# A change to a kernel

A Trainium2 kernel in Tile. Each change is traced through the code before it is run; then its result is given, and at the end why.

## The inputs

From the reference program:

~~~python
D_MODEL = 2048
BATCH = 1
SEQ = 256
DEPTH = 1
CHUNK = 64
N_MIXERS = 4
D_FF = 4 * D_MODEL
NORM_EPS = 1e-6
RET_HEADS = 8
RET_DK = D_MODEL // RET_HEADS
RET_DV = 2 * D_MODEL // RET_HEADS
RET_IN = 2 * RET_HEADS * RET_DK + 2 * RET_HEADS * RET_DV
ROPE_BASE = 10000.0
GDN_HEADS = 16
GDN_DK = D_MODEL // GDN_HEADS
GDN_DV = D_MODEL // GDN_HEADS
GDN_QKV = GDN_HEADS * (2 * GDN_DK + GDN_DV)
GDN_IN = GDN_QKV + GDN_HEADS * GDN_DV + 2 * GDN_HEADS
CONV_WIDTH = 4
GLA_HEADS = 4
GLA_DK = D_MODEL // 2 // GLA_HEADS
GLA_DV = D_MODEL // GLA_HEADS
GLA_GATE_RANK = 16
GLA_TAU = 16.0
GLA_IN = 2 * GLA_HEADS * GLA_DK + 2 * GLA_HEADS * GLA_DV + GLA_GATE_RANK
LRU_WIDTH = D_MODEL
LRU_BLOCKS = 16
LRU_BLOCK = LRU_WIDTH // LRU_BLOCKS
LRU_C = 8.0
kernel_name = "interleaved_hybrid_chunk_causal_encoder"
F32 = jnp.float32
~~~

The reference program's inputs, by name, type and shape:

~~~text
x: float32 [1, 256, 2048]
norm1: float32 [1, 2048]
norm2: float32 [1, 2048]
final_norm: float32 [2048]
ret_w_in: float32 [1, 2048, 12288]
ret_gn_gain: float32 [1, 8, 512]
ret_w_out: float32 [1, 4096, 2048]
gdn_w_in: float32 [0, 2048, 8224]
gdn_conv_w: float32 [0, 4, 6144]
gdn_a_log: float32 [0, 16]
gdn_dt_bias: float32 [0, 16]
gdn_norm_gain: float32 [0, 128]
gdn_w_out: float32 [0, 2048, 2048]
gla_w_in: float32 [0, 2048, 6160]
gla_w_gate_up: float32 [0, 16, 1024]
gla_gate_bias: float32 [0, 1024]
gla_norm_gain: float32 [0, 4, 512]
gla_w_out: float32 [0, 2048, 2048]
lru_w_in: float32 [0, 2048, 4096]
lru_conv_w: float32 [0, 4, 2048]
lru_conv_b: float32 [0, 2048]
lru_w_rgate: float32 [0, 16, 128, 128]
lru_b_rgate: float32 [0, 16, 128]
lru_w_igate: float32 [0, 16, 128, 128]
lru_b_igate: float32 [0, 16, 128]
lru_lambda: float32 [0, 2048]
lru_w_out: float32 [0, 2048, 2048]
mlp_w_up: float32 [1, 2048, 8192]
mlp_w_down: float32 [1, 8192, 2048]
~~~

## The kernel

This version passes the check below.

~~~python
from contextlib import ExitStack
import numpy as np
import concourse.bass as bass
import concourse.tile as tile
from concourse import mybir
from concourse._compat import with_exitstack
F32 = mybir.dt.float32
F32R = mybir.dt.float32r
AF = mybir.ActivationFunctionType
ALU = mybir.AluOpType
PSUM = bass.MemoryType.PSUM
P = 128
T = 256
D = 2048
KT = D // P
H = 8
DK = 256
DV = 512
VT = H * DV // P
FF = 8192
CHUNK = 64
EPS = 1e-6
NB = T // P
@with_exitstack
def trunk_kernel(ctx: ExitStack, tc: tile.TileContext, io, out):
    nc = tc.nc
    cp = ctx.enter_context(tc.tile_pool(name="cp", bufs=1))
    wp = ctx.enter_context(tc.tile_pool(name="wp", bufs=3))
    ps = ctx.enter_context(tc.tile_pool(name="ps", bufs=8, space=PSUM))
    def bank(name):
        return ps.tile([P, 512], F32, tag="bank", name=name)
    def load_block(src, rows, cols):
        raw = wp.tile([P, 2048], F32, tag="raw", name="raw", bufs=3)
        nc.sync.dma_start(raw, src)
        parts = []
        for s in range(2):
            wh = wp.tile([P, 1024], F32R, tag="wh", name="wh", bufs=4)
            wl = wp.tile([P, 1024], F32R, tag="wl", name="wl", bufs=4)
            r = raw[:, s * 1024 : (s + 1) * 1024]
            nc.scalar.copy(wh, r)
            nc.vector.tensor_sub(wl, r, wh.bitcast(F32))
            for k in range(rows // 2):
                sl = slice(k * cols, (k + 1) * cols)
                parts.append((wh[:, sl], wl[:, sl]))
        return parts
    def proj_cols(src, xs, accs, fillers=()):
        for g in range(KT // 4):
            parts = load_block(src[g], 4, 512)
            for j, (wh, wl) in enumerate(parts):
                kt = 4 * g + j
                for o, acc in enumerate(accs):
                    c = slice(o * P, (o + 1) * P)
                    nc.tensor.matmul(acc[:, :T], wh[:, c], xs[:, kt, 0, :], start=(kt == 0), stop=False)
                    nc.tensor.matmul(acc[:, :T], wh[:, c], xs[:, kt, 1, :], start=False, stop=False)
                    nc.tensor.matmul(acc[:, :T], wl[:, c], xs[:, kt, 0, :], start=False, stop=(kt == KT - 1))
            for f in [f for at, f in fillers if at == g]:
                f()
    def proj_rows(blocks, per, xs, accs, nk, fillers=()):
        nc_ = len(accs[0])
        kt = 0
        for g, src in enumerate(blocks):
            parts = load_block(src, per, 2048 // per)
            for wh, wl in parts:
                for b in range(NB):
                    t = slice(b * P, (b + 1) * P)
                    for c in range(nc_):
                        n = slice(c * 512, (c + 1) * 512)
                        nc.tensor.matmul(accs[b][c], xs[:, kt, 0, t], wh[:, n], start=(kt == 0), stop=False)
                        nc.tensor.matmul(accs[b][c], xs[:, kt, 0, t], wl[:, n], start=False, stop=False)
                    for c in range(nc_):
                        n = slice(c * 512, (c + 1) * 512)
                        nc.tensor.matmul(accs[b][c], xs[:, kt, 1, t], wh[:, n], start=False, stop=(kt == nk - 1))
                kt += 1
            for f in [f for at, f in fillers if at == g]:
                f()
    xs = cp.tile([P, KT, 2, T], F32R, tag="xs", name="xs")
    ys = cp.tile([P, VT, 2, T], F32R, tag="ys", name="ys")
    norm1 = cp.tile([P, KT], F32, name="norm1")
    norm2 = cp.tile([P, KT], F32, name="norm2")
    gain = cp.tile([P, VT], F32, name="gain")
    ident = cp.tile([P, P], F32, name="ident")
    ones = cp.tile([P, P], F32, name="ones")
    nc.scalar.dma_start(norm1, io["norm1"])
    nc.vector.memset(ones, 1.0)
    mhalf = cp.tile([P, 1], F32, name="mhalf")
    nc.vector.memset(mhalf, -0.5)
    def rsqrt(r, v):
        nc.gpsimd.tensor_tensor(r, v, mhalf, op=ALU.pow)
    def split_scaled(dst, src, scale):
        nc.scalar.activation(dst[:, 0, :], src, AF.Copy, scale=scale)
        nc.vector.scalar_tensor_tensor(
            dst[:, 1, :], src, scale, dst[:, 0, :].bitcast(F32), op0=ALU.mult, op1=ALU.subtract
        )
    with tc.tile_pool(name="ap", bufs=1) as ap:
        sq = ap.tile([P, 4, T], F32, name="sq")
        sqs = ap.tile([P, T], F32, name="sqs")
        for g in range(4):
            xr = wp.tile([P, 2048], F32, tag="raw", name="xr", bufs=3)
            xr = xr[:, :1024]
            nc.sync.dma_start(xr, io["xT"][:, 4 * g : 4 * g + 4].rearrange("p k t -> p (k t)"))
            for j in range(4):
                split_scaled(xs[:, 4 * g + j], xr[:, j * T : (j + 1) * T], norm1[:, 4 * g + j : 4 * g + j + 1])
            nc.gpsimd.tensor_tensor(sq.rearrange("p k t -> p (k t)"), xr, xr, op=ALU.mult)
            for j in range(4):
                if g == 0 and j == 0:
                    nc.gpsimd.tensor_copy(sqs, sq[:, 0])
                else:
                    nc.gpsimd.tensor_add(sqs, sqs, sq[:, j])
        nc.scalar.dma_start(ident, io["ident"])
        nc.scalar.dma_start(gain, io["gain"])
        nc.scalar.dma_start(norm2, io["norm2"])
        cosr = ap.tile([P, T], F32, name="cosr")
        sinr = ap.tile([P, T], F32, name="sinr")
        dec = ap.tile([P, H, T], F32, name="dec")
        nc.scalar.dma_start(cosr, io["cos"])
        nc.scalar.dma_start(sinr, io["sin"])
        nc.scalar.dma_start(dec, io["dec"])
        rs = ap.tile([P, NB], F32, name="rs")
        ms = ap.tile([P, NB], F32, name="ms")
        rsrow = ap.tile([P, T], F32, name="rsrow")
        dg = ap.tile([P, NB, P], F32, name="dg")
        def first_norm():
            pss = bank("pss")
            for b in range(NB):
                nc.tensor.matmul(pss[:, b : b + 1], sqs[:, b * P : (b + 1) * P], ones[:, 0:1], start=True, stop=True)
            nc.vector.tensor_scalar(ms, pss[:, :NB], 1.0 / D, EPS, op0=ALU.mult, op1=ALU.add)
            for b in range(NB):
                rsqrt(rs[:, b : b + 1], ms[:, b : b + 1])
                nc.vector.tensor_scalar_mul(dg[:, b], ident, rs[:, b : b + 1])
            psr = bank("psr")
            for b in range(NB):
                nc.tensor.matmul(psr[:, b * P : (b + 1) * P], ones, dg[:, b], start=True, stop=True)
            nc.vector.tensor_copy(rsrow, psr[:, :T])
            nc.vector.tensor_mul(cosr, cosr, rsrow)
            nc.vector.tensor_mul(sinr, sinr, rsrow)
        st = {}
        def gates(h, fillers):
            acc = [[bank("acc_g")] for _ in range(NB)]
            proj_rows(io["w_g"][h], 4, xs, acc, KT, fillers)
            sg = ap.tile([P, NB, DV], F32, tag="sg", name="sg")
            for b in range(NB):
                nc.scalar.activation(sg[:, b], acc[b][0], AF.Silu, scale=rs[:, b : b + 1])
            st["sg"] = sg
        def queries(h, fillers):
            acc = [bank("acc_qk") for _ in range(4)]
            proj_cols(io["w_qk"][h], xs, acc, fillers)
            qk = ap.tile([P, 2, 2, T], F32, tag="qk", name="qk")
            for i in range(2):
                a1, a2 = acc[2 * i][:, :T], acc[2 * i + 1][:, :T]
                t = [ap.tile([P, T], F32, tag="rot", name="rot", bufs=4) for _ in range(4)]
                nc.vector.tensor_mul(t[0], a1, cosr)
                nc.vector.tensor_mul(t[1], a2, sinr)
                nc.vector.tensor_mul(t[2], a1, sinr)
                nc.vector.tensor_mul(t[3], a2, cosr)
                nc.vector.tensor_sub(qk[:, i, 0], t[0], t[1])
                nc.vector.tensor_add(qk[:, i, 1], t[2], t[3])
            st["qk"] = qk
        def values(h, fillers):
            acc = [[bank("acc_v")] for _ in range(NB)]
            proj_rows(io["w_v"][h], 4, xs, acc, KT, fillers)
            v = ap.tile([P, NB, 2, DV], F32R, tag="v", name="v")
            for b in range(NB):
                split_scaled(v[:, b], acc[b][0], rs[:, b : b + 1])
            st["v"] = v
        def scores(h):
            qk = st["qk"]
            pst = bank("pst")
            for b in range(NB):
                q = slice(b * P, T)
                to = slice(0, T) if b == 0 else slice(T, T + P)
                for i in range(2):
                    nc.tensor.matmul(
                        pst[:, to], qk[:, 1, i, b * P : (b + 1) * P], qk[:, 0, i, q], start=(i == 0), stop=(i == 1)
                    )
            sd = ap.tile([P, 384], F32, tag="sd", name="sd")
            sh = ap.tile([P, 384], F32R, tag="sh", name="sh")
            sl = ap.tile([P, 384], F32R, tag="sl", name="sl")
            nc.vector.tensor_mul(sd[:, :T], pst[:, :T], dec[:, h])
            nc.vector.tensor_mul(sd[:, T:384], pst[:, T:384], dec[:, h, :P])
            nc.scalar.copy(sh, sd)
            nc.vector.tensor_sub(sl, sd, sh.bitcast(F32))
            st["s"] = sh, sl
        def mix(h):
            sh, sl = st["s"]
            v, sg = st["v"], st["sg"]
            y = ap.tile([P, NB, DV], F32, tag="y", name="y")
            for b in range(NB):
                po = bank("po")
                terms = []
                for j in range(b + 1):
                    c = slice(b * P, (b + 1) * P) if j == 0 else slice(T, T + P)
                    terms += [(sh[:, c], v[:, j, 0]), (sh[:, c], v[:, j, 1]), (sl[:, c], v[:, j, 0])]
                for n, (s, w) in enumerate(terms):
                    nc.tensor.matmul(po, s, w, start=(n == 0), stop=(n == len(terms) - 1))
                stats = ap.tile([P, 6], F32, tag="stats", name="stats", bufs=2)
                mv = ap.tile([P, 2], F32, tag="mv", name="mv", bufs=2)
                ve = ap.tile([P, 1], F32, tag="ve", name="ve", bufs=2)
                rv = ap.tile([P, 1], F32, tag="rv", name="rv", bufs=2)
                nc.vector.bn_stats(stats, po)
                nc.vector.bn_aggr(mv, stats)
                nc.vector.tensor_scalar_add(ve, mv[:, 1:2], EPS)
                rsqrt(rv, ve)
                nc.vector.scalar_tensor_tensor(
                    y[:, b], po, mv[:, 0:1], sg[:, b], op0=ALU.subtract, op1=ALU.mult
                )
                nc.scalar.activation(y[:, b], y[:, b], AF.Copy, scale=rv)
            st["y"] = y
        def turn(h):
            y = st["y"]
            for i in range(2):
                pt = bank("pt")
                for j in range(2):
                    c = (2 * i + j) * P
                    for b in range(NB):
                        nc.tensor.transpose(pt[:, (j * NB + b) * P : (j * NB + b + 1) * P], y[:, b, c : c + P], ident)
                for j in range(2):
                    k = 4 * h + 2 * i + j
                    split_scaled(ys[:, k], pt[:, j * T : (j + 1) * T], gain[:, k : k + 1])
        for h in range(H):
            gates(h, [(1, first_norm)] if h == 0 else [(1, lambda h=h: mix(h - 1))])
            queries(h, [] if h == 0 else [(1, lambda h=h: turn(h - 1))])
            values(h, [(1, lambda h=h: scores(h))])
        acc0 = [[bank("acc_o") for _ in range(2)] for _ in range(NB)]
        proj_rows(io["w_o"][0], 2, ys, acc0, VT, [(1, lambda: mix(H - 1)), (4, lambda: turn(H - 1))])
    mp = ctx.enter_context(tc.tile_pool(name="mp", bufs=1))
    x = mp.tile([P, NB, D], F32, name="x")
    nc.gpsimd.dma_start(x, io["x"].rearrange("(b p) d -> p b d", p=P))
    x1s = cp.tile([P, KT, 2, T], F32R, tag="xs", name="x1s")
    scr = mp.tile([P, 1024], F32, name="scr")
    ss = mp.tile([P, NB, 4], F32, name="ss")
    def add_residual(acc, half):
        for b in range(NB):
            for c in range(2):
                n = slice(half * 1024 + c * 512, half * 1024 + (c + 1) * 512)
                nc.vector.tensor_add(x[:, b, n], acc[b][c], x[:, b, n])
    def sum_squares(b, half, col):
        n = slice(half * 1024, (half + 1) * 1024)
        nc.vector.tensor_tensor_reduce(
            out=scr, in0=x[:, b, n], in1=x[:, b, n], scale=1.0, scalar=0.0,
            op0=ALU.mult, op1=ALU.add, accum_out=ss[:, b, col : col + 1],
        )
    def turn_x(half):
        for i in range(4):
            pt = bank("ptx")
            k0 = half * 8 + 2 * i
            for j in range(2):
                for b in range(NB):
                    c = (k0 + j) * P
                    nc.tensor.transpose(pt[:, (j * NB + b) * P : (j * NB + b + 1) * P], x[:, b, c : c + P], ident)
            for j in range(2):
                split_scaled(x1s[:, k0 + j], pt[:, j * T : (j + 1) * T], norm2[:, k0 + j : k0 + j + 1])
        for b in range(NB):
            sum_squares(b, half, half)
    add_residual(acc0, 0)
    acc1 = [[bank("acc_o") for _ in range(2)] for _ in range(NB)]
    proj_rows(io["w_o"][1], 2, ys, acc1, VT, [(2, lambda: turn_x(0))])
    add_residual(acc1, 1)
    turn_x(1)
    rs2 = mp.tile([P, NB], F32, name="rs2")
    ms2 = mp.tile([P, NB], F32, name="ms2")
    dg2 = mp.tile([P, NB, P], F32, name="dg2")
    rsrow2 = mp.tile([P, T], F32, name="rsrow2")
    def token_scale(r, b):
        nc.vector.tensor_add(ms2[:, b : b + 1], ss[:, b, 0:1], ss[:, b, 1:2])
        nc.vector.tensor_scalar(ms2[:, b : b + 1], ms2[:, b : b + 1], 1.0 / D, EPS, op0=ALU.mult, op1=ALU.add)
        rsqrt(r[:, b : b + 1], ms2[:, b : b + 1])
    def second_norm():
        psr = bank("psr2")
        for b in range(NB):
            token_scale(rs2, b)
            nc.vector.tensor_scalar_mul(dg2[:, b], ident, rs2[:, b : b + 1])
            nc.tensor.matmul(psr[:, b * P : (b + 1) * P], ones, dg2[:, b], start=True, stop=True)
        nc.vector.tensor_copy(rsrow2, psr[:, :T])
    fnorm = mp.tile([P, D], F32, name="fnorm")
    nc.scalar.dma_start(fnorm, io["final_norm"])
    rs3 = mp.tile([P, NB], F32, name="rs3")
    for fh in range(2):
        hs = cp.tile([P, VT, 2, T], F32R, tag="ys", name="hs")
        for c in range(8):
            acc = [bank("acc_u") for _ in range(4)]
            proj_cols(io["w_up"][8 * fh + c], x1s, acc, [(1, second_norm)] if fh == 0 and c == 0 else ())
            for o in range(4):
                t = mp.tile([P, T], F32, tag="t", name="t", bufs=3)
                s = mp.tile([P, T], F32, tag="s", name="s", bufs=3)
                k = 4 * c + o
                nc.vector.scalar_tensor_tensor(t, acc[o][:, :T], 0.0, rsrow2, op0=ALU.max, op1=ALU.mult)
                nc.scalar.activation(s, t, AF.Square)
                nc.scalar.copy(hs[:, k, 0], s)
                nc.vector.tensor_sub(hs[:, k, 1], s, hs[:, k, 0].bitcast(F32))
        for half in range(2):
            acc = [[bank("acc_d") for _ in range(2)] for _ in range(NB)]
            proj_rows(io["w_down"][fh][half], 2, hs, acc, VT)
            add_residual(acc, half)
            if fh == 1:
                n = slice(half * 1024, (half + 1) * 1024)
                for b in range(NB):
                    sum_squares(b, half, half)
                    nc.vector.tensor_mul(x[:, b, n], x[:, b, n], fnorm[:, n])
    for b in range(NB):
        token_scale(rs3, b)
        nc.scalar.activation(x[:, b, :1024], x[:, b, :1024], AF.Copy, scale=rs3[:, b : b + 1])
        nc.vector.tensor_scalar_mul(x[:, b, 1024:], x[:, b, 1024:], rs3[:, b : b + 1])
        nc.sync.dma_start(out[b * P : (b + 1) * P, :], x[:, b])
def _tables():
    f = np.float32
    inv = f(10000.0) ** (-np.arange(0, DK, 2, dtype=f) / f(DK))
    ang = np.arange(T, dtype=f)[None, :] * inv.astype(f)[:, None]
    cos, sin = np.cos(ang).astype(f), np.sin(ang).astype(f)
    lg = np.log1p(-np.exp2(-5.0 - np.arange(H, dtype=np.float64)))
    j, i = np.arange(P)[:, None], np.arange(T)[None, :]
    seen = (j // CHUNK) <= (i // CHUNK)
    dist = np.abs(i - j)
    dec = np.exp(lg[None, :, None] * dist[:, None, :]) * seen[:, None, :] * DK**-0.5
    return cos, sin, np.ascontiguousarray(dec.astype(f))
def _blocks(w, rows, cols):
    k, n = w.shape
    w = w.reshape(k // (P * rows), rows, P, n // cols, cols).transpose(3, 0, 2, 1, 4)
    return np.ascontiguousarray(w).reshape(n // cols, k // (P * rows), P, rows * cols)
def kernel(**inputs):
    import concourse.bacc as bacc
    from concourse.bass_utils import run_bass_kernel_spmd
    a = {k: np.asarray(v) for k, v in inputs.items()}
    x = a["x"][0]
    w_in = a["ret_w_in"][0]
    qk, v, g = w_in[:, : 2 * D], w_in[:, 2 * D : 4 * D], w_in[:, 4 * D :]
    qk = qk.reshape(D, 2, H, DK).transpose(0, 2, 1, 3).reshape(D, 2 * D)
    w_down = a["mlp_w_down"][0].reshape(2, FF // 2, D)
    cos, sin, dec = _tables()
    def cols(u, n):
        return np.ascontiguousarray(u.reshape(n, P).T)
    arrays = {
        "x": x,
        "xT": np.ascontiguousarray(x.T.reshape(KT, P, T).transpose(1, 0, 2)),
        "norm1": cols(a["norm1"][0], KT),
        "norm2": cols(a["norm2"][0], KT),
        "gain": cols(a["ret_gn_gain"][0], VT),
        "final_norm": np.ascontiguousarray(np.broadcast_to(a["final_norm"], (P, D))),
        "w_qk": _blocks(qk, 4, 512),
        "w_v": _blocks(v, 4, 512),
        "w_g": _blocks(g, 4, 512),
        "w_o": _blocks(a["ret_w_out"][0], 2, 1024),
        "w_up": _blocks(a["mlp_w_up"][0], 4, 512),
        "w_down": np.stack([_blocks(w_down[i], 2, 1024) for i in range(2)]),
        "cos": cos,
        "sin": sin,
        "dec": dec,
        "ident": np.eye(P, dtype=np.float32),
    }
    arrays = {f"in_{k}": np.ascontiguousarray(u) for k, u in arrays.items()}
    nc = bacc.Bacc("TRN2", target_bir_lowering=False, num_devices=1)
    io = {k[3:]: nc.dram_tensor(k, u.shape, F32, kind="ExternalInput").ap() for k, u in arrays.items()}
    out = nc.dram_tensor("out", (T, D), F32, kind="ExternalOutput").ap()
    with tile.TileContext(nc) as tc:
        trunk_kernel(tc, io, out)
    r = run_bass_kernel_spmd(nc, [arrays], core_ids=[0])
    return r.results[0]["out"].reshape(1, T, D)
~~~

## The check

Each version is built for the chip and then run in the instruction-level simulator with its race detector on. The run must end, and the outputs must be finite and agree with the reference within bounds. A version can fail by a data race, a semaphore race, a deadlock, NaN or inf, wrong values, a read of memory that it has not written, or a refusal by the build. The simulator fills memory that was never written with NaN and refuses most reads of bytes that still belong to an earlier tile. Tile gives a tile its slot at its first write; tiles of one tag take their slots in the order in which the code first writes them, while other ready work may be reordered; a deadlock over slots is found when the kernel is built.

## Change 1, to the kernel above

~~~diff
--- before.py
+++ after.py
@@ -50,39 +50,52 @@
                 kt = 4 * g + j
                 for o, acc in enumerate(accs):
                     c = slice(o * P, (o + 1) * P)
-                    nc.tensor.matmul(acc[:, :T], wh[:, c], xs[:, kt, 0, :], start=(kt == 0), stop=False)
-                    nc.tensor.matmul(acc[:, :T], wh[:, c], xs[:, kt, 1, :], start=False, stop=False)
+                    both = xs[:, kt].rearrange("p a t -> p (a t)")
+                    nc.tensor.matmul(acc, wh[:, c], both, start=(kt == 0), stop=False)
                     nc.tensor.matmul(acc[:, :T], wl[:, c], xs[:, kt, 0, :], start=False, stop=(kt == KT - 1))
             for f in [f for at, f in fillers if at == g]:
                 f()
-    def proj_rows(blocks, per, xs, accs, nk, fillers=()):
-        nc_ = len(accs[0])
+    def proj_rows(blocks, per, xs, accs, nk, before=(), after=(), late=0, done=None):
+        nch = len(accs[0])
+        kept = []
+        def add(kt, wh, wl, b, cs):
+            t = slice(b * P, (b + 1) * P)
+            for c in cs:
+                n = slice(c * 512, (c + 1) * 512)
+                nc.tensor.matmul(accs[b][c], xs[:, kt, 0, t], wh[:, n], start=(kt == 0), stop=False)
+                nc.tensor.matmul(accs[b][c], xs[:, kt, 0, t], wl[:, n], start=False, stop=False)
+            for c in cs:
+                n = slice(c * 512, (c + 1) * 512)
+                nc.tensor.matmul(accs[b][c], xs[:, kt, 1, t], wh[:, n], start=False, stop=(kt == nk - 1))
         kt = 0
         for g, src in enumerate(blocks):
-            parts = load_block(src, per, 2048 // per)
-            for wh, wl in parts:
-                for b in range(NB):
-                    t = slice(b * P, (b + 1) * P)
-                    for c in range(nc_):
-                        n = slice(c * 512, (c + 1) * 512)
-                        nc.tensor.matmul(accs[b][c], xs[:, kt, 0, t], wh[:, n], start=(kt == 0), stop=False)
-                        nc.tensor.matmul(accs[b][c], xs[:, kt, 0, t], wl[:, n], start=False, stop=False)
-                    for c in range(nc_):
-                        n = slice(c * 512, (c + 1) * 512)
-                        nc.tensor.matmul(accs[b][c], xs[:, kt, 1, t], wh[:, n], start=False, stop=(kt == nk - 1))
+            for f in [f for at, f in before if at == g]:
+                f()
+            for wh, wl in load_block(src, per, 2048 // per):
+                if kt < nk - late:
+                    for b in range(NB):
+                        add(kt, wh, wl, b, range(nch))
+                else:
+                    kept.append((kt, wh, wl))
                 kt += 1
-            for f in [f for at, f in fillers if at == g]:
+            for f in [f for at, f in after if at == g]:
                 f()
+        for b in range(NB):
+            for c in range(nch):
+                for k, wh, wl in kept:
+                    add(k, wh, wl, b, [c])
+                if done:
+                    done(b, c)
     xs = cp.tile([P, KT, 2, T], F32R, tag="xs", name="xs")
-    ys = cp.tile([P, VT, 2, T], F32R, tag="ys", name="ys")
+    xr = cp.tile([P, KT, T], F32, tag="ys", name="xr", padded_shape=[P, VT * 2, T])
     norm1 = cp.tile([P, KT], F32, name="norm1")
     norm2 = cp.tile([P, KT], F32, name="norm2")
     gain = cp.tile([P, VT], F32, name="gain")
     ident = cp.tile([P, P], F32, name="ident")
     ones = cp.tile([P, P], F32, name="ones")
+    mhalf = cp.tile([P, 1], F32, name="mhalf")
     nc.scalar.dma_start(norm1, io["norm1"])
     nc.vector.memset(ones, 1.0)
-    mhalf = cp.tile([P, 1], F32, name="mhalf")
     nc.vector.memset(mhalf, -0.5)
     def rsqrt(r, v):
         nc.gpsimd.tensor_tensor(r, v, mhalf, op=ALU.pow)
@@ -94,27 +107,23 @@
     with tc.tile_pool(name="ap", bufs=1) as ap:
         sq = ap.tile([P, 4, T], F32, name="sq")
         sqs = ap.tile([P, T], F32, name="sqs")
-        for g in range(4):
-            xr = wp.tile([P, 2048], F32, tag="raw", name="xr", bufs=3)
-            xr = xr[:, :1024]
-            nc.sync.dma_start(xr, io["xT"][:, 4 * g : 4 * g + 4].rearrange("p k t -> p (k t)"))
-            for j in range(4):
-                split_scaled(xs[:, 4 * g + j], xr[:, j * T : (j + 1) * T], norm1[:, 4 * g + j : 4 * g + j + 1])
-            nc.gpsimd.tensor_tensor(sq.rearrange("p k t -> p (k t)"), xr, xr, op=ALU.mult)
+        cosr = ap.tile([P, T], F32, name="cosr")
+        sinr = ap.tile([P, T], F32, name="sinr")
+        dec = ap.tile([P, H, T], F32, name="dec")
+        def load_x(g):
+            ks = slice(4 * g, 4 * g + 4)
+            nc.sync.dma_start(xr[:, ks], io["xT"][:, ks])
+            for k in range(4 * g, 4 * g + 4):
+                split_scaled(xs[:, k], xr[:, k], norm1[:, k : k + 1])
+            nc.gpsimd.tensor_tensor(sq, xr[:, ks], xr[:, ks], op=ALU.mult)
             for j in range(4):
                 if g == 0 and j == 0:
                     nc.gpsimd.tensor_copy(sqs, sq[:, 0])
                 else:
                     nc.gpsimd.tensor_add(sqs, sqs, sq[:, j])
-        nc.scalar.dma_start(ident, io["ident"])
-        nc.scalar.dma_start(gain, io["gain"])
-        nc.scalar.dma_start(norm2, io["norm2"])
-        cosr = ap.tile([P, T], F32, name="cosr")
-        sinr = ap.tile([P, T], F32, name="sinr")
-        dec = ap.tile([P, H, T], F32, name="dec")
-        nc.scalar.dma_start(cosr, io["cos"])
-        nc.scalar.dma_start(sinr, io["sin"])
-        nc.scalar.dma_start(dec, io["dec"])
+        def load_constants():
+            for t, name in ((ident, "ident"), (gain, "gain"), (norm2, "norm2"), (cosr, "cos"), (sinr, "sin"), (dec, "dec")):
+                nc.sync.dma_start(t, io[name])
         rs = ap.tile([P, NB], F32, name="rs")
         ms = ap.tile([P, NB], F32, name="ms")
         rsrow = ap.tile([P, T], F32, name="rsrow")
@@ -134,9 +143,12 @@
             nc.vector.tensor_mul(cosr, cosr, rsrow)
             nc.vector.tensor_mul(sinr, sinr, rsrow)
         st = {}
-        def gates(h, fillers):
+        def gates(h, before, after):
             acc = [[bank("acc_g")] for _ in range(NB)]
-            proj_rows(io["w_g"][h], 4, xs, acc, KT, fillers)
+            proj_rows(io["w_g"][h], 4, xs, acc, KT, before, after)
+            st["acc_g"] = acc
+        def gate_silu():
+            acc = st["acc_g"]
             sg = ap.tile([P, NB, DV], F32, tag="sg", name="sg")
             for b in range(NB):
                 nc.scalar.activation(sg[:, b], acc[b][0], AF.Silu, scale=rs[:, b : b + 1])
@@ -146,7 +158,13 @@
             proj_cols(io["w_qk"][h], xs, acc, fillers)
             qk = ap.tile([P, 2, 2, T], F32, tag="qk", name="qk")
             for i in range(2):
-                a1, a2 = acc[2 * i][:, :T], acc[2 * i + 1][:, :T]
+                both = []
+                for o in (2 * i, 2 * i + 1):
+                    a = ap.tile([P, T], F32, tag="sum", name="sum", bufs=3)
+                    nc.scalar.copy(a, acc[o][:, T:])
+                    nc.vector.tensor_add(a, acc[o][:, :T], a)
+                    both.append(a)
+                a1, a2 = both
                 t = [ap.tile([P, T], F32, tag="rot", name="rot", bufs=4) for _ in range(4)]
                 nc.vector.tensor_mul(t[0], a1, cosr)
                 nc.vector.tensor_mul(t[1], a2, sinr)
@@ -157,7 +175,7 @@
             st["qk"] = qk
         def values(h, fillers):
             acc = [[bank("acc_v")] for _ in range(NB)]
-            proj_rows(io["w_v"][h], 4, xs, acc, KT, fillers)
+            proj_rows(io["w_v"][h], 4, xs, acc, KT, (), fillers)
             v = ap.tile([P, NB, 2, DV], F32R, tag="v", name="v")
             for b in range(NB):
                 split_scaled(v[:, b], acc[b][0], rs[:, b : b + 1])
@@ -217,28 +235,41 @@
                     k = 4 * h + 2 * i + j
                     split_scaled(ys[:, k], pt[:, j * T : (j + 1) * T], gain[:, k : k + 1])
         for h in range(H):
-            gates(h, [(1, first_norm)] if h == 0 else [(1, lambda h=h: mix(h - 1))])
-            queries(h, [] if h == 0 else [(1, lambda h=h: turn(h - 1))])
+            if h == 0:
+                gates(h, [(g, lambda g=g: load_x(g)) for g in range(4)], [(3, load_constants)])
+                ys = cp.tile([P, VT, 2, T], F32R, tag="ys", name="ys")
+                queries(h, [(1, first_norm), (1, gate_silu)])
+            else:
+                gates(h, (), [(1, lambda h=h: mix(h - 1))])
+                gate_silu()
+                queries(h, [(1, lambda h=h: turn(h - 1))])
             values(h, [(1, lambda h=h: scores(h))])
         acc0 = [[bank("acc_o") for _ in range(2)] for _ in range(NB)]
-        proj_rows(io["w_o"][0], 2, ys, acc0, VT, [(1, lambda: mix(H - 1)), (4, lambda: turn(H - 1))])
+        proj_rows(io["w_o"][0], 2, ys, acc0, VT, (), [(1, lambda: mix(H - 1)), (4, lambda: turn(H - 1))])
     mp = ctx.enter_context(tc.tile_pool(name="mp", bufs=1))
     x = mp.tile([P, NB, D], F32, name="x")
     nc.gpsimd.dma_start(x, io["x"].rearrange("(b p) d -> p b d", p=P))
     x1s = cp.tile([P, KT, 2, T], F32R, tag="xs", name="x1s")
-    scr = mp.tile([P, 1024], F32, name="scr")
+    scr = mp.tile([P, 512], F32, name="scr")
     ss = mp.tile([P, NB, 4], F32, name="ss")
-    def add_residual(acc, half):
-        for b in range(NB):
-            for c in range(2):
-                n = slice(half * 1024 + c * 512, half * 1024 + (c + 1) * 512)
-                nc.vector.tensor_add(x[:, b, n], acc[b][c], x[:, b, n])
-    def sum_squares(b, half, col):
-        n = slice(half * 1024, (half + 1) * 1024)
+    ms2 = mp.tile([P, NB], F32, name="ms2")
+    def add_residual(acc, half, b, c):
+        n = slice(half * 1024 + c * 512, half * 1024 + (c + 1) * 512)
+        nc.vector.tensor_add(x[:, b, n], acc[b][c], x[:, b, n])
+    def sum_squares(b, q):
+        n = slice(q * 512, (q + 1) * 512)
         nc.vector.tensor_tensor_reduce(
             out=scr, in0=x[:, b, n], in1=x[:, b, n], scale=1.0, scalar=0.0,
-            op0=ALU.mult, op1=ALU.add, accum_out=ss[:, b, col : col + 1],
+            op0=ALU.mult, op1=ALU.add, accum_out=ss[:, b, q : q + 1],
         )
+    def partial_sum(b):
+        m = ms2[:, b : b + 1]
+        nc.vector.tensor_scalar(m, ss[:, b, 0:1], ss[:, b, 1:2], D * EPS, op0=ALU.add, op1=ALU.add)
+        nc.vector.tensor_add(m, m, ss[:, b, 2:3])
+    def token_scale(r, b):
+        m = ms2[:, b : b + 1]
+        nc.vector.tensor_scalar(m, ss[:, b, 3:4], m, 1.0 / D, op0=ALU.add, op1=ALU.mult)
+        rsqrt(r[:, b : b + 1], m)
     def turn_x(half):
         for i in range(4):
             pt = bank("ptx")
@@ -250,30 +281,50 @@
             for j in range(2):
                 split_scaled(x1s[:, k0 + j], pt[:, j * T : (j + 1) * T], norm2[:, k0 + j : k0 + j + 1])
         for b in range(NB):
-            sum_squares(b, half, half)
-    add_residual(acc0, 0)
+            for c in range(2):
+                sum_squares(b, 2 * half + c)
+    for b in range(NB):
+        for c in range(2):
+            add_residual(acc0, 0, b, c)
     acc1 = [[bank("acc_o") for _ in range(2)] for _ in range(NB)]
-    proj_rows(io["w_o"][1], 2, ys, acc1, VT, [(2, lambda: turn_x(0))])
-    add_residual(acc1, 1)
+    proj_rows(io["w_o"][1], 2, ys, acc1, VT, (), [(2, lambda: turn_x(0))])
+    for b in range(NB):
+        for c in range(2):
+            add_residual(acc1, 1, b, c)
     turn_x(1)
     rs2 = mp.tile([P, NB], F32, name="rs2")
-    ms2 = mp.tile([P, NB], F32, name="ms2")
     dg2 = mp.tile([P, NB, P], F32, name="dg2")
     rsrow2 = mp.tile([P, T], F32, name="rsrow2")
-    def token_scale(r, b):
-        nc.vector.tensor_add(ms2[:, b : b + 1], ss[:, b, 0:1], ss[:, b, 1:2])
-        nc.vector.tensor_scalar(ms2[:, b : b + 1], ms2[:, b : b + 1], 1.0 / D, EPS, op0=ALU.mult, op1=ALU.add)
-        rsqrt(r[:, b : b + 1], ms2[:, b : b + 1])
     def second_norm():
         psr = bank("psr2")
         for b in range(NB):
+            partial_sum(b)
             token_scale(rs2, b)
             nc.vector.tensor_scalar_mul(dg2[:, b], ident, rs2[:, b : b + 1])
             nc.tensor.matmul(psr[:, b * P : (b + 1) * P], ones, dg2[:, b], start=True, stop=True)
         nc.vector.tensor_copy(rsrow2, psr[:, :T])
     fnorm = mp.tile([P, D], F32, name="fnorm")
-    nc.scalar.dma_start(fnorm, io["final_norm"])
+    nc.gpsimd.dma_start(fnorm, io["final_norm"])
     rs3 = mp.tile([P, NB], F32, name="rs3")
+    def finish(b, half, c):
+        add_residual(acc, half, b, c)
+        sum_squares(b, 2 * half + c)
+        if half == 1 and c == 0:
+            partial_sum(b)
+        if half == 1 and c == 1:
+            token_scale(rs3, b)
+        q = 2 * half + c
+        n = slice(q * 512, (q + 1) * 512)
+        nc.vector.tensor_mul(x[:, b, n], x[:, b, n], fnorm[:, n])
+        if half == 1 and c == 1:
+            r = rs3[:, b : b + 1]
+            for q in range(4):
+                n = slice(q * 512, (q + 1) * 512)
+                if q % 2:
+                    nc.scalar.activation(x[:, b, n], x[:, b, n], AF.Copy, scale=r)
+                else:
+                    nc.vector.tensor_scalar_mul(x[:, b, n], x[:, b, n], r)
+                nc.sync.dma_start(out[b * P : (b + 1) * P, n], x[:, b, n])
     for fh in range(2):
         hs = cp.tile([P, VT, 2, T], F32R, tag="ys", name="hs")
         for c in range(8):
@@ -283,24 +334,20 @@
                 t = mp.tile([P, T], F32, tag="t", name="t", bufs=3)
                 s = mp.tile([P, T], F32, tag="s", name="s", bufs=3)
                 k = 4 * c + o
-                nc.vector.scalar_tensor_tensor(t, acc[o][:, :T], 0.0, rsrow2, op0=ALU.max, op1=ALU.mult)
+                nc.scalar.copy(s, acc[o][:, T:])
+                nc.vector.tensor_add(s, acc[o][:, :T], s)
+                nc.vector.scalar_tensor_tensor(t, s, 0.0, rsrow2, op0=ALU.max, op1=ALU.mult)
                 nc.scalar.activation(s, t, AF.Square)
                 nc.scalar.copy(hs[:, k, 0], s)
                 nc.vector.tensor_sub(hs[:, k, 1], s, hs[:, k, 0].bitcast(F32))
         for half in range(2):
             acc = [[bank("acc_d") for _ in range(2)] for _ in range(NB)]
-            proj_rows(io["w_down"][fh][half], 2, hs, acc, VT)
-            add_residual(acc, half)
-            if fh == 1:
-                n = slice(half * 1024, (half + 1) * 1024)
-                for b in range(NB):
-                    sum_squares(b, half, half)
-                    nc.vector.tensor_mul(x[:, b, n], x[:, b, n], fnorm[:, n])
-    for b in range(NB):
-        token_scale(rs3, b)
-        nc.scalar.activation(x[:, b, :1024], x[:, b, :1024], AF.Copy, scale=rs3[:, b : b + 1])
-        nc.vector.tensor_scalar_mul(x[:, b, 1024:], x[:, b, 1024:], rs3[:, b : b + 1])
-        nc.sync.dma_start(out[b * P : (b + 1) * P, :], x[:, b])
+            last = fh == 1
+            proj_rows(
+                io["w_down"][fh][half], 2, hs, acc, VT,
+                late=4 if last and half == 1 else 0,
+                done=(lambda b, c: finish(b, half, c)) if last else (lambda b, c: add_residual(acc, half, b, c)),
+            )
 def _tables():
     f = np.float32
     inv = f(10000.0) ** (-np.arange(0, DK, 2, dtype=f) / f(DK))
~~~

### Trace

**Step 1. The hunks in order.**
- `proj_cols`: two matmuls become one 512-wide matmul into `acc`. The `wl` matmul still writes `acc[:, :T]`.
- `proj_rows`: gains `before`, `after`, `late`, `done` and a list `kept` of `wh`/`wl` slices.
- `xr` moves from tag "raw" to tag "ys" in `cp` with a padded shape. `ys` is created later. `mhalf` is allocated earlier.
- `load_x(g)` and `load_constants` become functions, and the constants go on the sync queue.
- `gates` is split. `gate_silu` reads `st["acc_g"]` and `rs`.
- `queries`: new tag "sum", 3 buffers, adds the two halves of each bank.
- Head loop: h = 0 runs `first_norm` and `gate_silu` inside `queries`.
- `scr` shrinks to 512 columns. `ss` uses four columns. `partial_sum` is added and `token_scale` is rewritten.
- `finish` replaces the tail. The up-projection adds the bank halves through `s`.

**Step 2. The 512-wide matmul.** `both = xs[:, kt].rearrange("p a t -> p (a t)")` takes [128, 2, 256] contiguous words and gives [128, 512]. The output is `acc`, [128, 512] F32, exactly one 2 KiB bank. At kt = 0 `start=True` clears the bank and writes all 512 columns: wh·hi in 0..255 and wh·lo in 256..511. The `wl` matmul then has `start=False` on columns whose bits are set, so it adds. At kt = 7 and kt = 15 both matmuls add. Sum of halves = wh·hi + wl·hi + wh·lo, the same three terms as before.

Is there harm in columns 256..511 never seeing `stop=True`? The Trainium skill's PSUM page says `last_mm` behaves the same as 0x0 and has no observable effect on hardware. The data there are complete after kt = 15, and Tile orders the readers by access. The printed lines do not show whether a builder check looks at the flag; some doubt remains.

**Step 3. Readers of both halves.** `nc.scalar.copy(a, acc[o][:, T:])`, then `nc.vector.tensor_add(a, acc[o][:, :T], a)`. The add has one PSUM input and one SBUF input, which is legal. It reads `a`, so it follows the copy, and the two engines do not meet in that bank. Tag "sum": i = 0 takes slots 0 and 1, and i = 1 takes slot 2 and then needs slot 0. Slot 0's last reader is `t[2]` of i = 0, written earlier in the code and dependent on nothing later. No cycle.

The up loop does the same with `s`: copy, add, then `t = max(s, 0) * rsrow2`, then `activation(s, t, Square)` overwrites `s` after its reader. The operands `s` and `rsrow2` both start at partition 0.

**Step 4. Start of head 0.** For g = 0, `load_x(0)` writes `xr[:, 0:4]` and `xs[:, 0..3]`, and block 0 then uses kt 0..3. For g = 2, it writes k = 8..11 and block 2 uses 8..11. For g = 3, 12..15. Every `xs` read follows its writer. `sq` is overwritten each g after its `tensor_add` reads, which Tile orders. `sqs` is first written by the copy at g = 0. `sq` and `xr[:, ks]` are both [128, 4, 256].

After g = 3, `load_constants` writes `ident`, `gain`, `norm2`, `cosr`, `sinr`, `dec`. The first reader is `first_norm` in `queries(0)` after block 1, later in the code. `mhalf` is set before any `rsqrt`.

**Step 5. Does `first_norm` find banks?** In `queries(0)` after block 1: `acc_g` holds 2, `acc_qk` holds 4 and cannot be released. `pss` and `psr` need 2 more. 2 + 4 + 2 = 8 = `bufs`. It fits without a wait. `gate_silu` then reads `rs`, written by `first_norm`, and frees two banks. `values(0)` takes 2 for `acc_v`, and `pst` one, from released slots.

For h = 1, `mix(0)` runs as a filler inside `gates(1)` and takes `st["sg"]` of head 0. `gate_silu()` for head 1 is called after `gates` returns, so the one "sg" slot is rewritten after that read. `mix(0)` adds two `po` to two `acc_g`, below eight. Head 7 is alike, with `mix(7)` in the `w_o[0]` pass beside four `acc0` banks.

**Step 6. Slot "ys".** `xr` is 16·256·4 = 16 KiB padded to `[P, VT * 2, T]`, 64 KiB, equal to `ys`. The last `xr` reader is `load_x(3)`. `ys` is first written in `turn(0)` during `queries(1)`. That order has no cycle. `turn` finds the name `ys` through the enclosing function, assigned at h = 0 before any call. `hs` follows `ys` as before.

**Step 7. Space during "ap".** In bytes per partition: cp is 32768 + 65536 + 512 + 512 + about 288, or 99616. wp is 24576 + 16384 + 16384 = 57344. ap with "sum" (3072) is about 49984. The sum is 206944, against about 208 KiB. Room of about 6 KB is left.

**Step 8. `late=4`.** `per` = 2, so each block gives two parts, one per `wh` tile. With nk = 32, kt 28..31 are kept: blocks 14 and 15, that is four `wh` and four `wl`, and both tags have `bufs=4`. kt 28 waits for the slot of kt 24, whose matmuls are already in the code before. No fifth tile is requested while the four are held. In the tail, for (b, c) = (0, 0) `add` runs k = 28..31 on `accs[0][0]`, then `done`. `start` was at kt = 0 and the last matmul at kt 31 has `stop=True`. With `late=0`, `kept` is empty and `done` just runs four times after the loop.

**Step 9. `finish` values.** `acc` is looked up when called, inside the same `proj_rows`, so it is the current half's banks. `half` is likewise current. Half 0 gives ss columns 0, 1. Half 1, b = 0, c = 0: column 2, then `partial_sum` = ss0 + ss1 + D·EPS + ss2. At c = 1: column 3, `token_scale` = (ss3 + m)/D, the mean plus EPS. Squares are taken before the `fnorm` multiply in each quarter. All four quarters have been multiplied before the scale by `r`; quarter 3 is multiplied just above. Each is stored to its own slice of `out`.

For the second norm, `turn_x(0)` fills columns 0, 1 and `turn_x(1)` fills 2, 3, before `second_norm`. `scr` [128, 512] matches the 512-wide slices.

**Step 10. Forecast.** Nothing followed to a failure. The riskiest new access is the read of `acc[o][:, T:]`, whose columns get no `stop=True`. For the chip it is closed by the full-bank `start=(kt == 0)` matmul writing them and by the skill's statement on `last_mm`; the doubt of step 2 about a check that looks at the flag remains. A lesser doubt is the builder's handling of `padded_shape`. The version is expected to pass.

Verdict before the run: it passes the check (chance of passing: 85 in 100).

### Result

The version passed the check.

## Why change 1 passed

A near version read memory that it had not written, or went out of bounds:

~~~text
RuntimeError: Attempt to read data for sbuf tensor rs_83 (id: 19) accessed memory that's uninitialized
~~~

From that version to this one:

~~~diff
--- before.py
+++ after.py
@@ -147,4 +147,7 @@
             acc = [[bank("acc_g")] for _ in range(NB)]
             proj_rows(io["w_g"][h], 4, xs, acc, KT, before, after)
+            st["acc_g"] = acc
+        def gate_silu():
+            acc = st["acc_g"]
             sg = ap.tile([P, NB, DV], F32, tag="sg", name="sg")
             for b in range(NB):
@@ -236,7 +239,8 @@
                 gates(h, [(g, lambda g=g: load_x(g)) for g in range(4)], [(3, load_constants)])
                 ys = cp.tile([P, VT, 2, T], F32R, tag="ys", name="ys")
-                queries(h, [(1, first_norm)])
+                queries(h, [(1, first_norm), (1, gate_silu)])
             else:
                 gates(h, (), [(1, lambda h=h: mix(h - 1))])
+                gate_silu()
                 queries(h, [(1, lambda h=h: turn(h - 1))])
             values(h, [(1, lambda h=h: scores(h))])
~~~

The weakest place is head 0's use of `rs`. Its only writer is `rsqrt(rs[:, b : b + 1], ms[:, b : b + 1])` inside `first_norm`, and `gate_silu` reads it through `scale=rs[:, b : b + 1]`. Change 1 moved `first_norm` from a filler of `gates(0)` to a filler of `queries(0)`.

In the near version the Silu lines still stood at the end of `gates`. `gates(0)` therefore emitted its activation before `queries(0)` emitted any write of `rs`. Tile derives dependencies from the order in which the code issues accesses, so a later write cannot be put ahead of an earlier read. The message names exactly that tensor, `rs_83`, as uninitialized.

The passing version keeps the banks in `st["acc_g"]` and runs `queries(h, [(1, first_norm), (1, gate_silu)])`. The loop `for f in [f for at, f in fillers if at == g]` keeps list order, so `rs` is written first. For later heads `gate_silu()` directly after `gates` is safe, since `rs` was filled at h = 0. Holding the two `acc_g` banks longer also fits: 2 + 4 `acc_qk` + `pss` + `psr` = 8.

The original kernel was protected by `[(1, first_norm)] if h == 0` inside `gates` itself, ahead of the Silu. The deciding rule comes from the code and the message. This version was not run on a chip.

The trace in hindsight. The forecast was right. Step 5 decided it: it places `first_norm` ahead of `gate_silu`, names `rs` as written there, and counts the banks to 8. It does not name the list-order line in `proj_cols` that fixes this order, and step 10 ranked `acc[o][:, T:]` as riskier than `rs`, which is where the near version broke.

The sums recount: 99616 + 57344 + 49984 = 206944 against about 208 KiB, and kt 28 to 31 hold four `wh` and four `wl`.

The result settles, for build and simulator, the open doubts over the missing `stop=True` on columns 256 to 511 and over `padded_shape`. Both had rested partly on unseen builder behaviour.

To carry over. When a change moves the code that first writes a tile into a later filler, find every reader of that tile on the first loop trip and check that the code issues each one after the moved write, including the order within one filler list.
